# A change to a kernel

A Trainium2 kernel in raw Bass. Each change is traced through the code before it is run; then its result is given, and at the end why.

## The inputs

From the reference program:

~~~python
D_MODEL = 2048
BATCH = 1
SEQ = 512
DEPTH = 1
D_MIX = D_MODEL
W_POOL = D_MIX // 4
W_CONV = D_MIX // 4
W_DSA = D_MIX // 4
W_NSA = D_MIX - W_POOL - W_CONV - W_DSA
HEAD_DIM = 128
POOL_WINDOWS = (2, 4, 8, 16)
N_POOL_GROUPS = len(POOL_WINDOWS)
POOL_GROUP = W_POOL // N_POOL_GROUPS
CONV_WIDTH = 31
DSA_HEADS = W_DSA // HEAD_DIM
IDX_HEADS = 8
IDX_DIM = 64
DSA_TOPK_MAX = 256
NSA_HEADS = W_NSA // HEAD_DIM
NSA_CMP_BLOCK = 32
NSA_CMP_STRIDE = 16
NSA_SEL_BLOCK = 64
NSA_SEL_TOPK = 16
NSA_WINDOW = 512
Q_BLOCK = 128
D_FF = ((8 * D_MODEL + 3 * 256 - 1) // (3 * 256)) * 256
DN_ALPHA = (2 * DEPTH) ** 0.25
DN_BETA = (8 * DEPTH) ** -0.25
ATTN_SCALE = HEAD_DIM ** -0.5
IDX_SCALE = (IDX_HEADS * IDX_DIM) ** -0.5
IN_SIZES = (
    W_POOL,
    W_CONV, W_CONV,
    W_DSA, HEAD_DIM, HEAD_DIM,
    IDX_HEADS * IDX_DIM, IDX_DIM, IDX_HEADS,
    W_NSA,
    HEAD_DIM, HEAD_DIM,
    HEAD_DIM, HEAD_DIM,
    HEAD_DIM, HEAD_DIM,
    NSA_HEADS * 3,
)
def setup_inputs(seed: int = 0) -> dict:
    key = jax.random.key(seed)
    ks = jax.random.split(key, 24)
    L = DEPTH
    def nrm(k, shape, scale):
        return jax.random.normal(k, shape, jnp.float32) * scale
    return {
        'x': nrm(ks[0], (BATCH, SEQ, D_MODEL), 1.0),
        'w_in': nrm(ks[1], (L, D_MODEL, D_IN), D_MODEL ** -0.5),
        'w_out': nrm(ks[2], (L, D_MIX, D_MODEL), D_MIX ** -0.5 * DN_BETA),
        'pool_w': nrm(ks[3], (L, N_POOL_GROUPS, POOL_GROUP, POOL_GROUP), POOL_GROUP ** -0.5),
        'pool_scale': 1.0 + nrm(ks[4], (L, W_POOL), 0.1),
        'conv_w': nrm(ks[5], (L, CONV_WIDTH, W_CONV), CONV_WIDTH ** -0.5),
        'conv_b': nrm(ks[6], (L, W_CONV), 0.02),
        'conv_ln_g': 1.0 + nrm(ks[7], (L, W_CONV), 0.05),
        'conv_ln_b': nrm(ks[8], (L, W_CONV), 0.02),
        'conv_pw_w': nrm(ks[9], (L, W_CONV, W_CONV), W_CONV ** -0.5),
        'conv_pw_b': nrm(ks[10], (L, W_CONV), 0.02),
        'cmp_pos_k': nrm(ks[11], (L, NSA_CMP_BLOCK, HEAD_DIM), 0.1),
        'cmp_pos_v': nrm(ks[12], (L, NSA_CMP_BLOCK, HEAD_DIM), 0.1),
        'cmp_k_w1': nrm(ks[13], (L, NSA_CMP_BLOCK * HEAD_DIM, HEAD_DIM), (NSA_CMP_BLOCK * HEAD_DIM) ** -0.5),
        'cmp_k_w2': nrm(ks[14], (L, HEAD_DIM, HEAD_DIM), HEAD_DIM ** -0.5),
        'cmp_v_w1': nrm(ks[15], (L, NSA_CMP_BLOCK * HEAD_DIM, HEAD_DIM), (NSA_CMP_BLOCK * HEAD_DIM) ** -0.5),
        'cmp_v_w2': nrm(ks[16], (L, HEAD_DIM, HEAD_DIM), HEAD_DIM ** -0.5),
        'ln1_g': 1.0 + nrm(ks[17], (L, D_MODEL), 0.05),
        'ln1_b': nrm(ks[18], (L, D_MODEL), 0.02),
        'ln2_g': 1.0 + nrm(ks[19], (L, D_MODEL), 0.05),
        'ln2_b': nrm(ks[20], (L, D_MODEL), 0.02),
        'w_gate_up': nrm(ks[21], (L, D_MODEL, 2 * D_FF), D_MODEL ** -0.5),
        'w_down': nrm(ks[22], (L, D_FF, D_MODEL), D_FF ** -0.5 * DN_BETA),
    }
def setup_inputs(seed=0):
    import zlib
    import numpy as np
    out = dict(_drawn_inputs(seed))
    spreads = {}
    factors = {'conv_b': 8.0,
     'conv_ln_g': 6.256,
     'conv_ln_b': 24.303,
     'conv_pw_b': 8.0,
     'cmp_pos_k': 8.0,
     'cmp_pos_v': 7.445,
     'cmp_k_w1': 4.116,
     'cmp_k_w2': 4.119,
     'ln1_b': 2.731,
     'ln2_b': 2.875,
     'pool_scale': 3.813}
    for name, (base, spread) in spreads.items():
        noise = np.random.default_rng([zlib.crc32(name.encode()), seed]).standard_normal(out[name].shape)
        drawn = base * np.exp(spread * noise) if base else spread * noise
        out[name] = jnp.asarray(drawn.astype(out[name].dtype))
    for name, factor in factors.items():
        out[name] = (out[name] * factor).astype(out[name].dtype)
    return out
~~~

## The kernel

This version passes the check below. Parts that the changes do not touch are left out, as marked.

~~~python
from collections import namedtuple
from contextlib import ExitStack
import numpy as np
import concourse.bass as bass
from concourse import mybir
F32 = mybir.dt.float32
F32R = mybir.dt.float32r
ALU = mybir.AluOpType
ACT = mybir.ActivationFunctionType
AX = mybir.AxisListType
P = 128
SEQ = 512
D_MODEL = 2048
KT = D_MODEL // P
TT = SEQ // P
# ... lines 16 to 30 left out
SLAB = 2048
# ... lines 32 to 59 left out
X1_BANKS = [0, 1, 2, 3, 4, 5, 0, 1, 2, 3, 6, 7, 0, 1, 2, 3]
# ... lines 61 to 63 left out
GRAN = SLAB // 2
SHIFT = 8
HALF_TOKS = SEQ // 2
# ... lines 67 to 69 left out
S_ORDER = ("s1", "s2", "s4", "s3")
# ... lines 71 to 80 left out
def build(nc, x, x_t, w_in, w_out, pool_w, pool_scale, conv_w, conv_b, conv_ln_g, conv_ln_b, conv_pw_w,
          conv_pw_b, cmp_pos_k, cmp_pos_v, cmp_k_w1, cmp_k_w2, cmp_v_w1, cmp_v_w2, ln1_g, ln1_b,
          ln2_g, ln2_b, w_gate_up, w_down, out):
    with ExitStack() as ctx:
        def sb(name, shape, dt=F32, where=ctx):
            return where.enter_context(nc.sbuf_tensor(name, shape, dt))
        def sem(name):
            return ctx.enter_context(nc.semaphore(name))
        psum = ctx.enter_context(nc.psum_tensor("psum", [P, 8, SEQ], F32))
        eps = sb("eps", [P, 1])
        std = sb("std", [P, TT])
        w_room = sb("w_room", [P, 4 * SLAB + P + SHIFT], F32R)
        w_hi, w_lo = (w_room[:, SHIFT + at:SHIFT + at + 2 * SLAB].rearrange("p (s n) -> p s n", s=2)
                      for at in (0, 2 * SLAB + P))
        act = sb("act", [P, 2, KT, SEQ], F32R)
        act_hi, act_lo = act[:, 0, :, :], act[:, 1, :, :]
        raw = sb("raw", [P, 2, SLAB])
        stats = sb("stats", [P, TT, 4, 6])
        moments = sb("moments", [P, TT, 2])
        rstd = sb("rstd", [P, TT])
        shift = sb("shift", [P, TT])
        ident = sb("ident", [P, P])
        mixing = ExitStack()
        with mixing:
            def sbm(name, shape):
                return sb(name, shape, F32, mixing)
# ... lines 107 to 122 left out
            row_max = sbm("row_max", [P, RING])
            neg_max = sbm("neg_max", [P, RING])
            row_sum = sbm("row_sum", [P, RING])
            row_inv = sbm("row_inv", [P, RING])
            cmp_m = sbm("cmp_m", [P, 16])
            cmp_r = sbm("cmp_r", [P, 16])
        feed = ExitStack()
        feed_ctx = ctx.enter_context(feed)
# ... lines 131 to 145 stand in the diff
        first_norm = ExitStack()
# ... lines 147 to 152 stand in the diff
        ln2_gain = sb("ln2_gain", [P, D_MODEL], F32, feed)
        ln2_bias = sb("ln2_bias", [P, D_MODEL], F32, feed)
        gains, biases = (ln1_gain, ln2_gain), (ln1_bias, ln2_bias)
        x_raw = proj[:, 0:KT, :]
        vec_nat = sel[0:VEC_ROWS, 0:SEQ]
        pos_nat = sel[0:2 * CMP_BLOCK, SEQ:SEQ + P]
        later = cmp_p[:, 0:P]
        ones = cmp_p[:, P:2 * P]
# ... lines 161 to 167 left out
        spare_1, spare_2 = ((x_room[:, at:at + SLAB], x_room[:, at + SLAB:at + 2 * SLAB])
                            for at in (SHIFT, SHIFT + 2 * SLAB))
        late = [(x_room[:, at:at + GRAN], x_room[:, at + GRAN:at + 2 * GRAN]) for at in range(0, 8 * GRAN, 2 * GRAN)]
        raw_slot = [raw[:, i // 2, (i % 2) * GRAN:(i % 2 + 1) * GRAN] for i in range(4)] + \
            [raw_c[:, i, :] for i in range(2)]
        def ring_hi(at):
            r = at % 4
            return w_room[:, r * GRAN:r * GRAN + GRAN]
        def ring_lo(at):
            r = at % 4
            return w_room[:, P + (4 + r) * GRAN:P + (4 + r) * GRAN + GRAN]
        def h_part(j, part):
            return (h01, h23)[j // 2][:, part, j % 2, :]
        kh = KT // 2
        s_hi = {"s1": xs_1[:, :, 0, :], "s2": xs_2[:, :, 0, :], "s4": xs_4[:, :, 0, :],
# ... lines 183 to 189 stand in the diff
        hid = temps[:, 3:5, :].rearrange("p a n -> p (a n)")
        r1 = [psum[:, 4 + i, 0:HALF_TOKS] for i in range(2)]
        r2, r3 = psum[:, 6, 0:HALF_TOKS], psum[:, 7, 0:HALF_TOKS]
        pt_flat = pt[:, :, :].rearrange("p a b -> p (a b)")
        aux_weights = {"v0": proj[:, S_IQ:S_IQ + 4, :].rearrange("p k s -> p (k s)"), "v1": raw[:, 1, :],
                       "pool": pt_flat[:, 0:SEQ], "pw": pt_flat[:, SEQ:SEQ + SLAB]}
        raw_loaded = [sem(f"raw_loaded{i}") for i in range(2)]
        aux_loaded = {name: sem(f"aux_loaded_{name}") for name in aux_weights}
# ... lines 198 to 261 left out
        resid_loaded = sem("resid_loaded")
        ln_loaded = sem("ln_loaded")
        tile_done = sem("tile_done")
        tile_added = sem("tile_added")
        var_ready = sem("var_ready")
        std_done = sem("std_done")
        rstd_ready = sem("rstd_ready")
# ... lines 269 to 274 stand in the diff
        hid_ready = sem("hid_ready")
# ... lines 276 to 282 stand in the diff
        hi_ready = sem("hi_ready")
        lo_ready = sem("lo_ready")
        t_ready = sem("t_ready")
        gran_done = sem("gran_done")
        down_tile = sem("down_tile")
        tail_tile = sem("tail_tile")
        late_low = sem("late_low")
# ... lines 290 to 322 left out
        def _(sp):
            def load(slot, src, shape_k):
                dst = raw[:, slot, 0:shape_k * (SLAB // shape_k)].rearrange("p (k n) -> p k n", k=shape_k)
# ... lines 326 to 328 left out
            def half_slab(n, h):
                dst = raw[:, n, h * GRAN:(h + 1) * GRAN].rearrange("p (k n) -> p k n", n=P)
# ... lines 331 to 343 left out
            for n in (2, 3):
                sp.wait_ge(half_lo, n + 1)
                load(n % 2, win[:, :, C_IQ + n * P:C_IQ + (n + 1) * P], KT)
            sp.wait_ge(split_done, N_IKWG - 1)
            ikwg = raw[:, 0, 0:KT * (W_IKW + W_NG)].rearrange("p (k n) -> p k n", k=KT)
            nc.sync.dma_start(ikwg[:, :, 0:W_IKW], win[:, :, C_IK:C_IK + W_IKW]).then_inc(raw_loaded[0], 16)
            nc.sync.dma_start(ikwg[:, :, W_IKW:], win[:, :, C_NG:C_NG + W_NG]).then_inc(raw_loaded[0], 16)
            with sp.Fori(0, 4) as c:
                sp.wait_ge(split_done, 2 * c + (N_CONV - 1))
                load(1, win[:, :, bass.ds(c * P + C_G, P)], KT)
                sp.wait_ge(split_done, 2 * c + N_CONV)
                load(0, win[:, :, bass.ds(c * P + C_A, P)], KT)
            def pairs(count, first, column):
                with sp.Fori(0, count) as c:
                    sp.wait_ge(split_done, 2 * c + (first - 1))
                    load(1, win[:, :, bass.ds(c * (2 * P) + column, P)], KT)
                    sp.wait_ge(split_done, 2 * c + first)
                    load(0, win[:, :, bass.ds(c * (2 * P) + (column + P), P)], KT)
# ... lines 362 to 385 left out
            nc.sync.dma_start(acc[:, :, :], x_dram).then_inc(resid_loaded, 16)
            nc.sync.dma_start(ln1_gain[:, :], ln1_g.to_broadcast([P, D_MODEL])).then_inc(ln_loaded, 16)
            nc.sync.dma_start(ln1_bias[:, :], ln1_b.to_broadcast([P, D_MODEL])).then_inc(ln_loaded, 16)
# ... lines 389 to 392 left out
            def gate_up(first, chunk):
                for u in range(2):
                    sp.wait_ge(split_done, first + (u - 1))
                    load((u + 1) % 2, wgu[:, :, bass.ds(chunk * P + u * D_FF, P)], KT)
# ... lines 397 to 409 left out
            def load_down(slot, group, d):
                dst = raw_slot[slot].rearrange("p (k n) -> p k n", n=SEQ)
                n, half = d // 2, d % 2
                nc.sync.dma_start(dst, wdown[:, bass.ds(group * 4 + 2 * half, 2), n * SEQ:(n + 1) * SEQ])\
# ... lines 414 to 491 left out
            nc.sync.dma_start(ln2_gain[:, :], ln2_g.to_broadcast([P, D_MODEL])).then_inc(ln_loaded, 16)
            nc.sync.dma_start(ln2_bias[:, :], ln2_b.to_broadcast([P, D_MODEL])).then_inc(ln_loaded, 16)
            def store(i, ready, blocks):
                sp.wait_ge(y_ready[i], ready)
                cols = slice(blocks[0] * SEQ, (blocks[-1] + 1) * SEQ)
                nc.sync.dma_start(out_dram[:, i, cols], acc[:, i, cols]).then_inc(stored, 16)
# ... lines 498 to 503 left out
        def _(pool):
            nc.gpsimd.memset(ident[:, :], 0.0).then_inc(const_ready, 1)
            pool.wait_ge(const_ready, 1)
            nc.gpsimd.affine_select(out=ident[:, :], in_=ident[:, :], compare_op=ALU.not_equal, fill=1.0,
                                    base=0, pattern=[[-1, P]], channel_multiplier=1).then_inc(ident_ready, 1)
            def split(slot, loads, n, words=SLAB, dst=None, used=-1):
# ... lines 510 to 519 left out
                nc.gpsimd.tensor_tensor(lo, raw[:, slot, 0:words], hi.bitcast(F32), ALU.subtract)\
# ... lines 521 to 545 left out
            split(0, 48, N_IKWG, KT * (W_IKW + W_NG))
# ... lines 547 to 562 left out
            def split_piece(m, c):
                slot, cols = (m + 1) % 2, slice(c * SLAB // 4, (c + 1) * SLAB // 4)
# ... lines 565 to 571 left out
                nc.gpsimd.tensor_tensor(w_lo[:, slot, cols], raw[:, slot, cols],
                                        w_hi[:, slot, cols].bitcast(F32), ALU.subtract).then_inc(piece_lo, 1)
# ... lines 574 to 598 left out
            for piece in range(4):
                pool.wait_ge(hi_ready, first_tail + 2 * piece + 2)
                nc.gpsimd.tensor_tensor(late[piece][1], raw_slot[TAIL_SLOTS[4 + piece][0]],
                                        late[piece][0].bitcast(F32), ALU.subtract).then_inc(late_low, 1)
        @block.tensor
        def _(pe):
# ... lines 605 to 609 left out
            def feature_slab(bank, slot, ready, m=P):
                pe.wait_ge(split_done, ready)
                for k in range(KT):
                    cols = slice(k * m, (k + 1) * m)
                    mm = passes(psum[0:m, bank, :], w_hi[:, slot, cols], w_lo[:, slot, cols],
                                act_hi[:, k, :], act_lo[:, k, :], k == 0, k == KT - 1)
# ... lines 616 to 627 left out
            def part_slab(n, ks, done):
                for k in ks:
                    cols = slice(k * P, (k + 1) * P)
# ... lines 631 to 634 left out
                    mm = passes(psum[:, n % 2, :], w_hi[:, n % 2, cols], w_lo[:, n % 2, cols],
                                act_hi[:, k, :], act_lo[:, k, :], k == 0, k == KT - 1)
                if ks[-1] == KT - 1:
# ... lines 638 to 641 left out
            for n in range(2):
                part_slab(n, range(kh, KT), 2 + n)
            pe.wait_ge(bank_free[0], 1)
            part_slab(2, range(0, kh), 4)
            part_slab(2, range(kh, KT), 5)
# ... lines 647 to 649 left out
            for c in range(4):
                nc.tensor.transpose(psum[:, 7, c * VEC_ROWS:(c + 1) * VEC_ROWS],
                                    sel[0:VEC_ROWS, c * P:(c + 1) * P], ident[0:VEC_ROWS, 0:VEC_ROWS])
            nc.tensor.transpose(psum[:, 7, 4 * VEC_ROWS:4 * VEC_ROWS + 2 * CMP_BLOCK], pos_nat,
                                ident[0:2 * CMP_BLOCK, 0:2 * CMP_BLOCK]).then_inc(vec_t, 1)
# ... lines 655 to 657 left out
            for i in range(TT):
                mm = nc.tensor.transpose(psum[:, 6, i * width:(i + 1) * width],
                                         proj[0:width, S_IKWG, i * P:(i + 1) * P], ident[0:width, 0:width])
            mm.then_inc(iwg_t, 1)
            pe.wait_ge(ik_dup, 16)
            for e in range(3 * IDX_HEADS):
# ... lines 664 to 666 left out
                half = slice(64 * (h % 2), 64 * (h % 2) + 64)
                keys = proj[0:64, S_IKWG, 0:(i + 1) * P] if h % 2 == 0 else ik_high[:, 0:(i + 1) * P]
                nc.tensor.matmul(psum[:, 2 + e % 4, 0:(i + 1) * P], proj[half, S_IQ + h // 2, i * P:(i + 1) * P],
# ... lines 670 to 676 left out
            for v, slot in enumerate((S_DV, S_SV, S_WV)):
                copied(pe, SLAB_OF[slot])
                for j in range(TT):
                    mm = nc.tensor.transpose(psum[:, 4 + v, j * P:(j + 1) * P], proj[:, slot, j * P:(j + 1) * P],
                                             ident[:, :])
# ... lines 682 to 731 left out
            for kv in range(2):
                pe.wait_ge(cmp_pre_ready, kv + 1)
                mm = nc.tensor.matmul(psum[:, 0, P + kv * CMP_BLOCK:P + kv * CMP_BLOCK + N_CMP],
                                      cmp_pre[:, kv * P:(kv + 1) * P], ident[0:N_CMP, 0:N_CMP],
# ... lines 736 to 759 left out
            def turn(g):
# ... lines 761 to 766 left out
                for j in range(i + 1):
                    mm = nc.tensor.transpose(psum[:, 4 + g % 2, j * P:(j + 1) * P],
                                             proj[:, T_SLOTS[g % RING], j * P:(j + 1) * P], ident[:, :])
# ... lines 770 to 788 left out
            def out_tile(n, part, i, slab, last=None):
                toks, out_ap = slice(i * P, (i + 1) * P), psum[:, 4 * (n % 2) + i, :]
                w_h, w_l = slab
                for k in range(4):
                    t, cols = 4 * part + k, slice(k * SEQ, (k + 1) * SEQ)
# ... lines 794 to 798 left out
            for g in range(TURN_LAG, N_TILES + WEIGH_LAG):
# ... lines 800 to 815 left out
                if g == HEADS * TT:
                    pe.wait_ge(cmp_prob, 1)
                    for h in range(HEADS):
                        if h >= 2:
                            pe.wait_ge(cmp_t_ready, h - 1)
                        for i in range(TT):
                            e = h * TT + i
                            mm = nc.tensor.matmul(psum[0:N_CMP, h % 2, i * P:(i + 1) * P],
                                                  cmp_p[:, e * N_CMP:(e + 1) * N_CMP], ident[:, :],
# ... lines 825 to 843 left out
                mm = out_tile(3, 0, i, ring(FF0 - 4))
            mm.then_inc(slab_done, 1)
            def turn_x1(i):
                pe.wait_ge(x1_ready[i], 1)
                for q in range(4):
                    e = 4 * i + q
                    if e in (10, 11):
                        pe.wait_ge(tile_added, TILES0 + 12 + (e - 8) + 1)
                    elif e >= 6:
                        pe.wait_ge(x1_lo, e - 5)
                    elif e >= 4:
                        pe.wait_ge(tile_added, TILES0 + 12 + (e - 4) + 1)
                    for k in range(4):
                        mm = nc.tensor.transpose(psum[:, X1_BANKS[e], k * P:(k + 1) * P],
                                                 acc[:, i, (4 * q + k) * P:(4 * q + k + 1) * P], ident[:, :])
                    mm.then_inc(x1_t, 1)
            for i in range(TT):
                if i >= 2:
                    turn_x1(i - 2)
                parts = [(1, spare_2), (2, spare_1), (3, ring(FF0 - 3))]
                if i == TT - 1:
                    parts = parts[2:] + parts[:2]
                for e, (part, slab) in enumerate(parts):
                    if i == 0:
                        pe.wait_ge(split_done, FF0 - 3 + part)
                    mm = out_tile(3, part, i, slab, last=e == 2)
                    if i == TT - 1:
# ... lines 871 to 888 stand in the diff
                for v in range(2):
                    u = v if half == 0 else 1 - v
                    pe.wait_ge(split_done, FF0 + 1 + u)
                    for k in range(KT):
                        cols = slice(k * P, (k + 1) * P)
                        mm = passes(psum[:, 4 + u, toks], w_hi[:, 1 - u, cols], w_lo[:, 1 - u, cols],
# ... lines 895 to 912 stand in the diff
            early, after = slice(0, HALF_TOKS), slice(HALF_TOKS, SEQ)
            def product(ch, e, out_ap, mov_hi, mov_lo, opens):
                pe.wait_ge(lo_ready, ch.q + e + 1)
                stat_hi, stat_lo = ring_hi(ch.at + e), ring_lo(ch.at + e)
                for k in range(kh):
                    cols = slice(k * P, (k + 1) * P)
                    nc.tensor.matmul(out_ap, stat_hi[:, cols], mov_hi[:, k, :], start=opens and k == 0, stop=False,
                                     skip_group_check=not opens)
                    nc.tensor.matmul(out_ap, stat_hi[:, cols], mov_lo[:, k, :], start=False, stop=False,
                                     skip_group_check=not opens)
                    mm = nc.tensor.matmul(out_ap, stat_lo[:, cols], mov_hi[:, k, :], start=False, stop=k == kh - 1,
                                          skip_group_check=not opens)
                mm.then_inc(gran_done, 1)
            def chunk(ch, first=False):
                pe.wait_ge(c11_done, ch.m + 1)
# ... lines 928 to 946 stand in the diff
                pe.wait_ge(p67_copied, ch.m + 1)
                product(ch, 6, r2, act_hi[:, kh:KT, after], act_lo[:, kh:KT, after], False)
            def down_products(i, k, stat, w_h, w_l, col):
                toks, cols, out_ap = slice(i * P, (i + 1) * P), slice(col * SEQ, (col + 1) * SEQ), psum[:, stat, :]
                nc.tensor.matmul(out_ap, h_part(k, 0)[:, toks], w_h[:, cols], start=k == 0, stop=False)
                nc.tensor.matmul(out_ap, h_part(k, 1)[:, toks], w_h[:, cols], start=False, stop=False)
                return nc.tensor.matmul(out_ap, h_part(k, 0)[:, toks], w_l[:, cols], start=False, stop=k == 3)
            def down(g, pieces, ahead=0):
                for d in pieces:
                    n, half = d // 2, d % 2
# ... lines 957 to 959 left out
                    for i in range(TT):
                        if half == 0:
                            pe.wait_ge(tile_added, g * 16 + (4 * n + TILES0 + 12 + i + 1 + 16 * ahead))
                        for k in (2 * half, 2 * half + 1):
# ... lines 964 to 966 left out
                        elif half == 1:
# ... lines 968 to 1009 left out
        def _(act):
            def half_high(n, h):
                at = slice(h * GRAN, (h + 1) * GRAN)
                nc.scalar.copy(w_hi[:, n % 2, at], raw[:, n % 2, at]).then_inc(half_hi, 1)
            for j in range(4):
# ... lines 1015 to 1017 left out
                for k in range(4 * j, 4 * j + 4):
                    nc.scalar.copy(act_hi[:, k, :], x_raw[:, k, :]).then_inc(xt_hi, 1)
# ... lines 1020 to 1072 left out
            for v, slot in enumerate((S_DV, S_SV, S_WV)):
                act.wait_ge(v_t, v + 1)
                nc.scalar.copy(proj[:, slot, :], psum[:, 4 + v, :]).then_inc(v_nat, 1)
            for kv in range(2):
                act.wait_ge(aux_used, 2 * kv + 2)
                nc.scalar.copy(cmp_pre[:, kv * P:(kv + 1) * P], psum[0:N_CMP, kv, 0:P]).then_inc(cmp_pre_ready, 1)
# ... lines 1079 to 1113 left out
            for h in range(HEADS):
                cols = slice(h * TT * N_CMP, (h + 1) * TT * N_CMP)
                nc.scalar.activation(cmp_p[:, cols], cmp_p[:, cols], ACT.Exp, scale=SLOPES_NSA[h])\
                    .then_inc(cmp_exp, 1)
            def turned(g):
# ... lines 1119 to 1123 left out
                nc.scalar.copy(dst, psum[:, 4 + g % 2, 0:(i + 1) * P].rearrange("p (b s) -> p b s", s=P))\
                    .then_inc(pt_ready, 1)
            def head_out(u):
                if closes_head(u):
                    o = head_of(u)
                    act.wait_ge(pv_done, u + 1)
                    nc.scalar.copy(act_hi[:, MIX_ORDER[8 + o], :], psum[:, 6 + o % 2, :]).then_inc(mix_hi, 1)
# ... lines 1131 to 1136 left out
                    head_out((g - OUT_LAG) // TT)
            def deviation(i, half):
                act.wait_ge(var_ready, TT * half + i + 1)
                nc.scalar.activation(std[:, i:i + 1], moments[:, i, 1:2], ACT.Sqrt, bias=eps[:, :])\
                    .then_inc(std_done, 1)
            def x1_high(i):
                for q in range(4):
                    e = 4 * i + q
# ... lines 1145 to 1150 stand in the diff
                x1_high(i - 1)
            x1_high(TT - 1)
            def gate(j):
                act.wait_ge(slab_done, FF0 + 2 + j)
                if j == 1:
# ... lines 1156 to 1166 stand in the diff
                nc.scalar.copy(ring_hi(at), src).then_inc(hi_ready, 1)
            def chunk_high(ch, e):
                if e == 0:
                    act.wait_ge(block_loaded[2 + ch.par], ch.k1)
                elif e in (1, 2):
                    act.wait_ge(t_ready, ch.m * 4 + e)
                elif e == 3:
                    act.wait_ge(block_loaded[4], ch.k2)
# ... lines 1175 to 1184 left out
            def tail_high(d):
# ... lines 1186 to 1189 left out
                else:
                    nc.scalar.copy(late[d - 4][0], raw_slot[slot]).then_inc(hi_ready, 1)
# ... lines 1192 to 1194 left out
            def early_high(h, ready):
                act.wait_ge(h1_ready, ready)
                nc.scalar.copy(h_part(h, 0)[:, 0:HALF_TOKS], p6_temp).then_inc(hid_hi, 1)
            def after_high(h, ready):
                act.wait_ge(h2_ready, ready)
                nc.scalar.copy(h_part(h, 0)[:, HALF_TOKS:SEQ], p67_temp).then_inc(hid_hi, 1)
            def chunk(ch, following, earlier=None, held=False):
                act.wait_ge(gran_done, ch.q + 1)
                nc.scalar.copy(p1_temp[ch.par], r1[ch.par]).then_inc(p1_copied, 1)
# ... lines 1204 to 1207 left out
                nc.scalar.copy(p5_temp, r3).then_inc(p5_copied, 1)
# ... lines 1209 to 1211 left out
                nc.scalar.copy(p6_temp, r2).then_inc(p6_copied, 1)
# ... lines 1213 to 1217 left out
                nc.scalar.copy(p67_temp, r2).then_inc(p67_copied, 1)
# ... lines 1219 to 1227 left out
                nc.scalar.activation(p1_temp[ch.par], p1_temp[ch.par], ACT.Silu).then_inc(g2_ready, 1)
                following(3)
            def down(g, held, following):
                for d in range(8):
                    act.wait_ge(gran_done, g * PER_GROUP + (DOWN_AT + d + 1))
                    if d < 4:
                        down_high(g, d + 4)
                    else:
# ... lines 1236 to 1253 stand in the diff
            residual(2)
            residual(3)
            act.wait_ge(slab_done, FF0 + 4)
            chunk_high(c2, 2)
            chunk_high(c2, 3)
            act.wait_ge(h2_ready, 1)
            nc.scalar.copy(h_part(1, 0)[:, 0:HALF_TOKS], p6_temp).then_inc(hid_hi, 1)
            s_high_parts(3)
# ... lines 1262 to 1276 left out
        def _(ve):
# ... lines 1278 to 1282 left out
            def half_low(n, h, count):
                at = slice(h * GRAN, (h + 1) * GRAN)
                ve.wait_ge(half_hi, count)
                nc.vector.tensor_tensor(w_lo[:, n % 2, at], raw[:, n % 2, at], w_hi[:, n % 2, at].bitcast(F32),
                                        ALU.subtract).then_inc(half_lo, 1)
            for j in range(4):
                half_low(j % 2, j // 2, j + 1)
                for k in range(4 * j, 4 * j + 4):
                    ve.wait_ge(xt_hi, k + 1)
                    nc.vector.tensor_tensor(act_lo[:, k, :], x_raw[:, k, :], act_hi[:, k, :].bitcast(F32), ALU.subtract)\
# ... lines 1293 to 1317 left out
            for e in range(3 * IDX_HEADS):
# ... lines 1319 to 1323 left out
                if h > 0:
                    ve.wait_ge(relu_used, e)
                    nc.vector.scalar_tensor_tensor(out=score, in0=relu_ring[:, e % 6, 0:w], scalar=weight,
                                                   in1=score, op0=ALU.mult, op1=ALU.add).then_inc(relu_used, 1)
# ... lines 1328 to 1331 left out
            for i in range(1, TT):
# ... lines 1333 to 1337 left out
                link(nc.vector.tensor_tensor(diagonal, diagonal, later[:, :], ALU.add))
# ... lines 1339 to 1343 left out
                link(nc.vector.tensor_tensor(score, score, dist[:, SEQ - w:SEQ], ALU.add))
            for c in range(4):
# ... lines 1346 to 1349 left out
                link(nc.vector.tensor_scalar(y[:, 1:], h_in[:, 0:SEQ - 1], vecs[:, c, tap:tap + 1],
                                             vecs[:, c, V_CB:V_CB + 1], ALU.mult, ALU.add))
                for tap in range(CONV_WIDTH - 2):
                    s = CONV_WIDTH - 1 - tap
                    link(nc.vector.scalar_tensor_tensor(out=y[:, s:], in0=h_in[:, 0:SEQ - s],
                                                        scalar=vecs[:, c, tap:tap + 1], in1=y[:, s:],
                                                        op0=ALU.mult, op1=ALU.add))
# ... lines 1357 to 1359 left out
                nc.vector.scalar_tensor_tensor(out=proj[:, CONV_OUT[c], :], in0=h_in, scalar=vecs[:, c, tap:tap + 1],
                                               in1=y, op0=ALU.mult, op1=ALU.add).then_inc(conv_out, 1)
            for g in range(4):
# ... lines 1363 to 1367 left out
                for s in range(g + 1):
                    step, dst = 2 ** s, bufs[s % 2]
                    nc.vector.tensor_copy(dst[:, 0:step], src[:, 0:step])
                    link(nc.vector.tensor_tensor(dst[:, step:], src[:, step:], src[:, 0:SEQ - step], ALU.add))
# ... lines 1372 to 1375 left out
                link(nc.vector.tensor_tensor(u[:, 0:win - 1], head, u[:, 0:win - 1], ALU.subtract))
                nc.vector.scalar_tensor_tensor(out=u[:, win - 1:], in0=src[:, win - 1:], scalar=1.0 / win,
                                               in1=u[:, win - 1:], op0=ALU.mult, op1=ALU.subtract)\
# ... lines 1379 to 1381 left out
            link(nc.vector.tensor_tensor(tmp_a, proj[:, CONV_OUT[0], :], proj[:, CONV_OUT[1], :], ALU.add))
            link(nc.vector.tensor_tensor(tmp_a, tmp_a, proj[:, CONV_OUT[2], :], ALU.add))
            nc.vector.tensor_tensor(tmp_a, tmp_a, proj[:, CONV_OUT[3], :], ALU.add).then_inc(channel_sum, 1)
            ve.wait_ge(mean_done, 1)
            for c in range(4):
                y = proj[:, CONV_OUT[c], :]
                nc.vector.tensor_tensor(y, y, psum[:, 2, :], ALU.subtract).then_inc(centred, 1)
            for c in range(1, 4):
                ve.wait_ge(squared, c + 1)
                ins = nc.vector.tensor_tensor(squares[:, 0, :], squares[:, 0, :], squares[:, c, :], ALU.add)
# ... lines 1392 to 1396 left out
            for kv, slot in enumerate((S_CK, S_CV)):
# ... lines 1398 to 1400 left out
                for a in range(2):
                    rows = slice(CMP_STRIDE * a, CMP_STRIDE * (a + 1))
                    at = pos[:, kv * CMP_BLOCK + CMP_STRIDE * a:kv * CMP_BLOCK + CMP_STRIDE * (a + 1)]
                    nc.vector.tensor_tensor(dst[:, rows, 0:N_CMP], src[:, :, a:a + N_CMP],
                                            at.unsqueeze(2).to_broadcast([P, CMP_STRIDE, N_CMP]),
                                            ALU.add).then_inc(blk_ready, 1)
# ... lines 1407 to 1413 left out
            def mix_lo(m, bank, **affine):
                lo, hi = act_lo[:, MIX_ORDER[m], :], act_hi[:, MIX_ORDER[m], :].bitcast(F32)
                ve.wait_ge(mix_hi, m + 1)
                if affine:
                    ins = nc.vector.scalar_tensor_tensor(out=lo, in0=psum[:, bank, :], in1=hi, op1=ALU.subtract,
                                                         **affine)
                else:
                    ins = nc.vector.tensor_tensor(lo, psum[:, bank, :], hi, ALU.subtract)
                ins.then_inc(mix_split, 1)
            def branch_lo(m):
# ... lines 1424 to 1426 left out
                else:
                    mix_lo(m, MIX_BANKS[m], scalar=vecs[:, chunk - 4, V_PB:V_PB + 1], op0=ALU.add)
            def add_distance(g):
# ... lines 1430 to 1438 left out
                nc.vector.tensor_tensor_reduce(out=proj[:, T_SLOTS[g % RING], 0:w], in0=psum[:, 2 + g % 2, 0:w], in1=d,
                                               scale=1.0, scalar=PICKED, op0=ALU.add, op1=ALU.max,
# ... lines 1441 to 1471 left out
            link(nc.vector.tensor_tensor(flat, psum[:, 0, 0:16 * N_CMP].rearrange("p (h e) -> p h e", h=HEADS),
                                         cmp_dist[:, :].unsqueeze(1).to_broadcast([P, HEADS, TT * N_CMP]), ALU.add))
            link(nc.vector.tensor_reduce(cmp_m[:, :], rows, AX.X, ALU.max))
            link(nc.vector.tensor_scalar(cmp_m[:, :], cmp_m[:, :], 0.1 * MASKED, None, ALU.max))
            nc.vector.tensor_tensor(rows, rows, cmp_m[:, :].unsqueeze(2).to_broadcast([P, 16, N_CMP]), ALU.subtract)\
# ... lines 1477 to 1479 left out
            def compressed_probs():
                ve.wait_ge(cmp_exp, HEADS)
                link(nc.vector.tensor_reduce(cmp_r[:, :], rows, AX.X, ALU.add))
# ... lines 1483 to 1505 left out
            def add_out(n, i):
                cols = acc[:, i, n * SEQ:(n + 1) * SEQ]
                tile_ready(ve, n, N_IN + 4 * n + 3, i)
                nc.vector.scalar_tensor_tensor(out=cols, in0=cols, scalar=ALPHA, in1=psum[:, 4 * (n % 2) + i, :],
                                               op0=ALU.mult, op1=ALU.add).then_inc(tile_added, 1)
                ve.wait_ge(tile_added, TILES0 + 4 * n + i + 1)
                link(nc.vector.bn_stats(stats[:, i, n, :], cols))
            def add_down(g, n, i):
                cols = acc[:, i, n * SEQ:(n + 1) * SEQ]
# ... lines 1515 to 1518 left out
                nc.vector.tensor_tensor(cols, cols, psum[:, i, :], ALU.add).then_inc(tile_added, 1)
            def add_tail(i, n, bank, tiles, count):
                cols = acc[:, i, n * SEQ:(n + 1) * SEQ]
                ve.wait_ge(tail_tile, tiles)
                nc.vector.tensor_tensor(cols, cols, psum[:, bank, :], ALU.add).then_inc(tile_added, 1)
# ... lines 1524 to 1528 left out
            def rstd_of(i, half):
                ve.wait_ge(std_done, TT * half + i + 1)
# ... lines 1531 to 1534 left out
            def centre(i, cols, count, half):
                ve.wait_ge(var_ready, count)
                y = acc[:, i, cols]
                link(nc.vector.scalar_tensor_tensor(out=y, in0=y, scalar=moments[:, i, 0:1],
                                                    in1=gains[half][:, cols], op0=ALU.subtract, op1=ALU.mult))
            def scale_and_shift(i, cols, count, done, half):
                ve.wait_ge(rstd_ready, count)
                y = acc[:, i, cols]
                nc.vector.scalar_tensor_tensor(out=y, in0=y, scalar=rstd[:, i:i + 1], in1=biases[half][:, cols],
                                               op0=ALU.mult, op1=ALU.add).then_inc(done[i], 1)
            def x1_split(i):
# ... lines 1546 to 1552 stand in the diff
            ve.wait_ge(resid_loaded, 16)
            for n in range(3):
                for i in range(TT):
                    add_out(n, i)
            ve.wait_ge(ln_loaded, 32)
            for i in range(TT):
                add_out(3, i)
                moments_of(i)
                centre(i, slice(0, D_MODEL), i + 1, 0)
                rstd_of(i, 0)
                scale_and_shift(i, slice(0, D_MODEL), i + 1, x1_ready, 0)
# ... lines 1564 to 1584 stand in the diff
            def chunk_low(ch, e):
                b11, b12, b22, b21 = raw_slot[2 + ch.par], raw_slot[ch.par], raw_slot[4], raw_slot[5]
                low(ch.q + e, ring_hi(ch.at + e), ring_lo(ch.at + e), (b11, b11, b11, b22, b12, b21, b11)[e])
                if e == 0:
                    ve.wait_ge(block_loaded[ch.par], ch.k1)
                    nc.vector.tensor_tensor(b11, b12, b11, ALU.subtract).then_inc(t_ready, 1)
                elif e == 1:
                    ve.wait_ge(block_loaded[4], ch.k2)
                    nc.vector.tensor_tensor(b11, b22, b11, ALU.subtract).then_inc(t_ready, 1)
                    nc.vector.tensor_tensor(b12, b22, b12, ALU.subtract).then_inc(t_ready, 1)
                elif e == 2:
                    ve.wait_ge(block_loaded[5], ch.k2)
                    nc.vector.tensor_tensor(b11, b21, b11, ALU.subtract).then_inc(t_ready, 1)
# ... lines 1598 to 1600 left out
            def tail_low(d):
                hi, lo = ring_hi(CHUNK_AT[1] + 7 + d), ring_lo(CHUNK_AT[1] + 7 + d)
                ve.wait_ge(hi_ready, first_tail + 2 * d + 1)
                nc.vector.tensor_tensor(lo, raw_slot[TAIL_SLOTS[d][0]], hi.bitcast(F32), ALU.subtract)\
                    .then_inc(lo_ready, 1)
            def early_low(h, count):
                ve.wait_ge(hid_hi, count)
                nc.vector.tensor_tensor(h_part(h, 1)[:, 0:HALF_TOKS], p6_temp,
                                        h_part(h, 0)[:, 0:HALF_TOKS].bitcast(F32), ALU.subtract).then_inc(hid_lo, 1)
            def after_low(h, count):
                ve.wait_ge(hid_hi, count)
                nc.vector.tensor_tensor(h_part(h, 1)[:, HALF_TOKS:SEQ], p67_temp,
                                        h_part(h, 0)[:, HALF_TOKS:SEQ].bitcast(F32), ALU.subtract).then_inc(hid_lo, 1)
            def chunk(ch, following, earlier=None, held=False):
# ... lines 1615 to 1621 left out
                nc.vector.tensor_tensor(p6_temp, p6_temp, p1, ALU.add).then_inc(p16_ready, 1)
# ... lines 1623 to 1625 left out
                nc.vector.tensor_tensor(p6_temp, r3, p6_temp, ALU.add).then_inc(c12_done, 1)
                following(0)
                ve.wait_ge(p67_copied, ch.m + 1)
                nc.vector.tensor_tensor(p67_temp, p67_temp, p1, ALU.add).then_inc(p167_ready, 1)
                ve.wait_ge(p5_copied, ch.m + 1)
                ve.wait_ge(p167_ready, ch.m + 1)
                nc.vector.tensor_tensor(p67_temp, p67_temp, p5_temp, ALU.add).then_inc(c22_ready, 1)
# ... lines 1633 to 1638 left out
                nc.vector.tensor_tensor(p1, r2, p1, ALU.add).then_inc(c21_done, 1)
# ... lines 1640 to 1645 left out
            def down(g, held, following):
                ve.wait_ge(scaled, TT)
                for d in range(8):
                    if d % 2 == 1:
                        for i in range(TT):
                            add_down(g, d // 2, i)
                    if d < 4:
                        down_low(g, d + 4)
                    else:
# ... lines 1655 to 1676 stand in the diff
            ve.wait_ge(slab_done, FF0 + 4)
            ve.wait_ge(silu_done, 2)
            ve.wait_ge(hid_lo, 2)
            nc.vector.tensor_tensor(hid, psum[:, 7, :], silu_g, ALU.mult).then_inc(h2_ready, 1)
            ve.wait_ge(h2_ready, 1)
            nc.vector.sem_inc(c12_done, 1)
            nc.vector.sem_inc(c21_done, 1)
            chunk_low(c2, 2)
            chunk_low(c2, 3)
            s_low_parts(3)
# ... lines 1687 to 1700 left out
            for e in range(16):
# ... lines 1702 to 1705 left out
                if n == 3:
                    moments_of(i)
                    width = SEQ if i == TT - 1 else D_MODEL
                    for at in range(0, D_MODEL, width):
                        cols = slice(at, at + width)
# ... lines 1711 to 1717 left out
def kernel(**inputs):
# ... lines 1719 to 1722 left out
    by_feature = inputs["x"][0].T.reshape(KT, P, SEQ).transpose(1, 0, 2)
# ... lines 1724 to 1728 left out
    out = nc.dram_tensor("out", (1, SEQ, D_MODEL), F32, kind="ExternalOutput").ap()
# ... lines 1730 to 1732 left out
~~~

## The check

Each version is built for the chip and then run in the instruction-level simulator with its race detector on. The run must end, and the outputs must be finite and agree with the reference within bounds. A version can fail by a data race, a semaphore race, a deadlock, NaN or inf, wrong values, a read of memory that it has not written, or a refusal by the build. The simulator fills memory that was never written with NaN and refuses most reads of bytes that still belong to an earlier tile.

## Change 1, to the kernel above

~~~diff
--- before.py
+++ after.py
@@ -131,15 +131,19 @@
         acc = sb("acc", [P, TT, D_MODEL], F32, feed)
         raw_c = sb("raw_c", [P, 2, GRAN], F32, feed)
         temps = sb("temps", [P, 5, HALF_TOKS], F32, feed)
+        a12_scope = ExitStack()
+        with a12_scope:
+            a12 = sb("a12", [P, KT // 2, HALF_TOKS], F32, a12_scope)
         h01 = sb("h01", [P, 2, 2, SEQ], F32R, feed)
-        s_scope = ExitStack()
-        with s_scope:
-            s_nat = sb("s_nat", [P, 2, GRAN], F32, s_scope)
+        a11_scope = ExitStack()
+        with a11_scope:
+            a11 = sb("a11", [P, KT // 2, HALF_TOKS], F32, a11_scope)
         h23 = sb("h23", [P, 2, 2, SEQ], F32R, feed)
-        s2_scope = ExitStack()
-        with s2_scope:
-            below_s2 = sb("below_s2", [P, 2 * SLAB + SHIFT], F32, s2_scope)
-            s2_nat = sb("s2_nat", [P, 2, GRAN], F32, s2_scope)
+        a2_scope = ExitStack()
+        with a2_scope:
+            below_a2 = sb("below_a2", [P, 2 * SLAB + SHIFT], F32, a2_scope)
+            a21 = sb("a21", [P, KT // 2, HALF_TOKS], F32, a2_scope)
+            a22 = sb("a22", [P, KT // 2, HALF_TOKS], F32, a2_scope)
         x_room = sb("x_room", [P, 4 * SLAB + SHIFT], F32R, feed)
         xs_1, xs_2 = (x_room[:, SHIFT + at:SHIFT + at + 2 * SLAB].rearrange("p (k a n) -> p k a n", a=2, n=HALF_TOKS)
                       for at in (0, 2 * SLAB))
@@ -147,6 +151,9 @@
         with first_norm:
             ln1_gain = sb("ln1_gain", [P, D_MODEL], F32, first_norm)
             ln1_bias = sb("ln1_bias", [P, D_MODEL], F32, first_norm)
+        s2_scope = ExitStack()
+        with s2_scope:
+            s2 = sb("s2", [P, KT // 2, HALF_TOKS], F32, s2_scope)
         s4_scope = ExitStack()
         with s4_scope:
             xs_4 = sb("xs_4", [P, KT // 2, 2, HALF_TOKS], F32R, s4_scope)
@@ -183,7 +190,7 @@
                 "s3": act_hi[:, 0:kh, HALF_TOKS:SEQ]}
         s_lo_part = {"s1": xs_1[:, :, 1, :], "s2": xs_2[:, :, 1, :], "s4": xs_4[:, :, 1, :],
                      "s3": act_lo[:, 0:kh, HALF_TOKS:SEQ]}
-        s_source = {"s1": s_nat, "s2": s2_nat, "s4": s_nat, "s3": s_nat}
+        s_source = {"s1": a22, "s2": s2, "s4": a12, "s3": a11}
         p1_temp = [temps[:, i, :] for i in range(2)]
         p5_temp, p6_temp, p67_temp = (temps[:, i, :] for i in (2, 3, 4))
         silu_g = temps[:, 1:3, :].rearrange("p a n -> p (a n)")
@@ -269,6 +276,7 @@
         x1_ready = [sem(f"x1_ready{i}") for i in range(TT)]
         x1_t = sem("x1_t")
         x1_hi = sem("x1_hi")
+        x1_kept = sem("x1_kept")
         x1_lo = sem("x1_lo")
         scaled = sem("scaled")
         silu_done = sem("silu_done")
@@ -276,7 +284,6 @@
         hid_hi = sem("hid_hi")
         hid_lo = sem("hid_lo")
         s_natural = sem("s_natural")
-        s_t = sem("s_t")
         s_high = sem("s_high")
         s_low = sem("s_low")
         block_loaded = [sem(f"block_loaded{i}") for i in range(6)]
@@ -871,18 +878,6 @@
                         mm.then_inc(slab_done, 1)
                     elif e == 2:
                         mm.then_inc(tile_done, 1)
-            def turn_s(e):
-                source = s_source[S_ORDER[e]]
-                for t in range(2):
-                    pe.wait_ge(s_natural, 2 * e + t + 1)
-                    for q in range(2):
-                        b = 2 * t + q
-                        if e > 0:
-                            pe.wait_ge(s_low, 4 * (e - 1) + b + 1)
-                        for k in range(4):
-                            mm = nc.tensor.transpose(psum[:, b, k * P:(k + 1) * P],
-                                                     source[:, t, (4 * q + k) * P:(4 * q + k + 1) * P], ident[:, :])
-                        mm.then_inc(s_t, 1)
             for half in range(2):
                 pe.wait_ge(x1_lo, 8 * half + 8)
                 toks = slice(half * half_toks, (half + 1) * half_toks)
@@ -895,18 +890,15 @@
                                     act_hi[:, k, toks], act_lo[:, k, toks], k == 0, k == KT - 1)
                         if half == 0 and (v, k) in ((0, 1), (1, KT // 2 - 1)):
                             turn_x1(2 + v)
-                        if half == 1 and v == 1 and k == KT // 2 - 1:
-                            turn_s(0)
                     if half == 1:
                         mm.then_inc(slab_done, 1)
+            pe.wait_ge(x1_kept, 4 * TT)
             for u in range(2):
                 pe.wait_ge(split_done, FF0 + 3 + u)
                 for k in range(KT):
                     cols = slice(k * P, (k + 1) * P)
                     mm = passes(psum[:, 6 + u, :], w_hi[:, u, cols], w_lo[:, u, cols],
                                 act_hi[:, k, :], act_lo[:, k, :], k == 0, k == KT - 1)
-                    if (u, k) in ((0, 1), (0, 12), (1, 3)):
-                        turn_s({(0, 1): 1, (0, 12): 2, (1, 3): 3}[u, k])
                 mm.then_inc(slab_done, 1)
             pe.wait_ge(hid_ready, 1)
             nc.tensor.sem_inc(c11_done, 2)
@@ -928,19 +920,19 @@
                 product(ch, 0, r1[ch.par], act_hi[:, 0:kh, early], act_lo[:, 0:kh, early], True)
                 pe.wait_ge(c12_done, ch.m + 1)
                 if first:
-                    pe.wait_ge(s_low, 4)
+                    pe.wait_ge(s_low, 2)
                 product(ch, 1, r3, s_hi["s1"], s_lo_part["s1"], True)
                 pe.wait_ge(c21_done, ch.m + 1)
                 if first:
-                    pe.wait_ge(s_low, 8)
+                    pe.wait_ge(s_low, 4)
                 product(ch, 2, r2, s_hi["s2"], s_lo_part["s2"], True)
                 pe.wait_ge(p5_copied, ch.m + 1)
                 if first:
-                    pe.wait_ge(s_low, 12)
+                    pe.wait_ge(s_low, 6)
                 product(ch, 3, r3, s_hi["s4"], s_lo_part["s4"], False)
                 pe.wait_ge(p6_copied, ch.m + 1)
                 if first:
-                    pe.wait_ge(s_low, 16)
+                    pe.wait_ge(s_low, 8)
                 product(ch, 4, r2, s_hi["s3"], s_lo_part["s3"], False)
                 pe.wait_ge(p1_copied, ch.m + 1)
                 product(ch, 5, r1[ch.par], act_hi[:, kh:KT, early], act_lo[:, kh:KT, early], False)
@@ -1145,6 +1137,13 @@
                     act.wait_ge(x1_t, e + 1)
                     nc.scalar.copy(act_hi[:, 4 * q:4 * q + 4, i * P:(i + 1) * P],
                                    psum[:, X1_BANKS[e], :].rearrange("p (k s) -> p k s", k=4)).then_inc(x1_hi, 1)
+                for q in range(4):
+                    kept = ((a11, a12), (a21, a22))[i // 2][q // 2]
+                    if i == TT - 1:
+                        act.wait_ge(x1_lo, 4 * i + q + 1)
+                    nc.scalar.copy(kept[:, 4 * (q % 2):4 * (q % 2) + 4, (i % 2) * P:(i % 2 + 1) * P],
+                                   psum[:, X1_BANKS[4 * i + q], :].rearrange("p (k s) -> p k s", k=4))\
+                        .then_inc(x1_kept, 1)
             deviation(0, 0)
             for i in range(1, TT):
                 deviation(i, 0)
@@ -1156,11 +1155,13 @@
                     act.wait_ge(hid_ready, 1)
                 nc.scalar.activation(silu_g, psum[:, 4 + 2 * j, :], ACT.Silu).then_inc(silu_done, 1)
             def s_high_parts(e):
-                for b in range(4):
-                    t, q = b // 2, b % 2
-                    act.wait_ge(s_t, 4 * e + b + 1)
-                    nc.scalar.copy(s_hi[S_ORDER[e]][:, 4 * q:4 * q + 4, t * P:(t + 1) * P],
-                                   psum[:, b, :].rearrange("p (k s) -> p k s", k=4)).then_inc(s_high, 1)
+                name = S_ORDER[e]
+                act.wait_ge(s_natural, (2, 6, 8, 6)[e])
+                if e in (1, 2):
+                    act.wait_ge(s_low, 2 * e)
+                for t in range(2):
+                    ks = slice(4 * t, 4 * t + 4)
+                    nc.scalar.copy(s_hi[name][:, ks, :], s_source[name][:, ks, :]).then_inc(s_high, 1)
             def residual(i):
                 nc.scalar.mul(acc[:, i, :], acc[:, i, :], ALPHA).then_inc(scaled, 1)
             def high(at, src):
@@ -1236,18 +1237,16 @@
                         following(d - 4)
                 early_high(held.h, held.m + 1)
                 after_high(held.h, held.m + 2)
+            s_high_parts(0)
+            s_high_parts(1)
             gate(0)
-            s_high_parts(0)
+            s_high_parts(2)
             act.wait_ge(hid_ready, 1)
+            act.wait_ge(s_low, 6)
             nc.scalar.copy(h_part(0, 0), hid).then_inc(hid_hi, 2)
-            act.wait_ge(s_t, 8)
-            act.wait_ge(s_natural, 6)
-            s_high_parts(1)
-            s_high_parts(2)
             gate(1)
             c2 = chunk_of(0, 0)
             chunk_high(c2, 0)
-            act.wait_ge(s_natural, 8)
             residual(0)
             residual(1)
             chunk_high(c2, 1)
@@ -1546,7 +1545,10 @@
                 for q in range(4):
                     e = 4 * i + q
                     here = (slice(None), slice(4 * q, 4 * q + 4), slice(i * P, (i + 1) * P))
-                    ve.wait_ge(x1_hi, e + 1)
+                    if i < TT - 1:
+                        ve.wait_ge(x1_kept, e + 1)
+                    else:
+                        ve.wait_ge(x1_hi, e + 1)
                     nc.vector.tensor_tensor(act_lo[here],
                                             psum[:, X1_BANKS[e], :].rearrange("p (k s) -> p k s", k=4),
                                             act_hi[here].bitcast(F32), ALU.subtract).then_inc(x1_lo, 1)
@@ -1564,21 +1566,18 @@
                 if i > 0:
                     x1_split(i - 1)
             x1_split(TT - 1)
-            def combine(e, out_nat, in0, in1, op):
+            def combine(e, out, in0, in1, op):
                 for t in range(2):
-                    nc.vector.tensor_tensor(out_nat[:, t, :], in0(t), in1(t), op).then_inc(s_natural, 1)
-            def first_half(i):
-                return acc[:, i, 0:GRAN]
-            def second_half(i):
-                return acc[:, i, GRAN:D_MODEL]
+                    ks = slice(4 * t, 4 * t + 4)
+                    nc.vector.tensor_tensor(out[:, ks, :], in0[:, ks, :], in1[:, ks, :], op).then_inc(s_natural, 1)
+                ve.wait_ge(s_natural, 2 * e + 2)
             def s_low_parts(e):
                 name = S_ORDER[e]
-                for b in range(4):
-                    t, q = b // 2, b % 2
-                    here = (slice(None), slice(4 * q, 4 * q + 4), slice(t * P, (t + 1) * P))
-                    ve.wait_ge(s_high, 4 * e + b + 1)
-                    nc.vector.tensor_tensor(s_lo_part[name][here], psum[:, b, :].rearrange("p (k s) -> p k s", k=4),
-                                            s_hi[name][here].bitcast(F32), ALU.subtract).then_inc(s_low, 1)
+                for t in range(2):
+                    ks = slice(4 * t, 4 * t + 4)
+                    ve.wait_ge(s_high, 2 * e + t + 1)
+                    nc.vector.tensor_tensor(s_lo_part[name][:, ks, :], s_source[name][:, ks, :],
+                                            s_hi[name][:, ks, :].bitcast(F32), ALU.subtract).then_inc(s_low, 1)
             def low(q, hi, lo, src):
                 ve.wait_ge(hi_ready, q + 1)
                 nc.vector.tensor_tensor(lo, src, hi.bitcast(F32), ALU.subtract).then_inc(lo_ready, 1)
@@ -1655,22 +1654,19 @@
                         following(d - 4)
                 early_low(held.h, held.m * 2 + 5)
                 after_low(held.h, held.m * 2 + 6)
-            combine(0, s_nat, lambda t: first_half(2 + t), lambda t: second_half(2 + t), ALU.add)
-            ve.wait_ge(s_natural, 2)
-            combine(1, s2_nat, lambda t: s_nat[:, t, :], first_half, ALU.subtract)
+            ve.wait_ge(x1_kept, 4 * TT)
+            combine(0, a22, a21, a22, ALU.add)
+            combine(1, s2, a22, a11, ALU.subtract)
+            combine(2, a11, a11, a21, ALU.subtract)
+            combine(3, a12, a12, s2, ALU.subtract)
             s_low_parts(0)
-            ve.wait_ge(s_t, 4)
-            ve.wait_ge(s_natural, 4)
-            combine(2, s_nat, second_half, lambda t: s2_nat[:, t, :], ALU.subtract)
+            s_low_parts(1)
             ve.wait_ge(slab_done, FF0 + 2)
             ve.wait_ge(silu_done, 1)
             nc.vector.tensor_tensor(hid, psum[:, 5, :], silu_g, ALU.mult).then_inc(hid_ready, 1)
-            s_low_parts(1)
+            s_low_parts(2)
             ve.wait_ge(hid_hi, 2)
             nc.vector.tensor_tensor(h_part(0, 1), hid, h_part(0, 0).bitcast(F32), ALU.subtract).then_inc(hid_lo, 2)
-            ve.wait_ge(s_t, 12)
-            combine(3, s_nat, first_half, lambda t: first_half(2 + t), ALU.subtract)
-            s_low_parts(2)
             c2 = chunk_of(0, 0)
             chunk_low(c2, 0)
             chunk_low(c2, 1)
~~~

### Trace

1. The hunks, in order.
- Scopes: `a12` under `h01`, `a11` under `h23`, `below_a2`/`a21`/`a22` under `x_room`. `s_nat` and `s2_nat` go.
- `s2` is opened after `first_norm`, ahead of `xs_4`.
- `s_source` maps s1 to `a22`, s2 to `s2`, s4 to `a12`, s3 to `a11`.
- Semaphore `x1_kept` is added and `s_t` removed.
- PE: `turn_s` and its calls go. `pe.wait_ge(x1_kept, 4 * TT)` is added before banks 6 and 7. The first chunk's `s_low` waits become 2, 4, 6, 8.
- ACT: `x1_high` also copies each turned bank to a kept quadrant. `s_high_parts` reads SBUF, and its call order changes.
- DVE: `x1_split` waits on `x1_kept` for i < 3. `combine` and `s_low_parts` work on SBUF tensors, with a new order.

2. Addresses. `a12` is 8*256*4 = 8192 bytes, equal to `h01` (2*2*512*4). `a11` likewise equals `h23`. `below_a2` is 4104*4 = 16416, then `a21` 16416..24608 and `a22` 24608..32800. `x_room` is 8200*4 = 32800, so no scope outgrows its cover. `xs_1` lies at 32..16416, clear of both, while `xs_2` lies at 16416..32800, on top of both. `s2` starts where `ln1_gain` did, as does `xs_4` (16 KiB), so `s2` is under the first half of `xs_4`. Space does not grow.

3. Do the kept copies hold the right quadrants? For i=0, q=0: `a11`, k 0..3, tokens 0..127. For i=1, q=3: `a12`, k 4..7, tokens 128..255. For i=3, q=2: `a22`, k 0..3, tokens 128..255. Each source bank is viewed as [P, 4, 128], which matches the destination. All four quadrants are filled by 16 copies before `ve.wait_ge(x1_kept, 4 * TT)`.

4. Can ACT's kept read meet DVE's read in one bank? The Trainium skill's PSUM page counts even two reads by different engines as a collision. For i < 3, DVE waits for `x1_kept >= e + 1`, so e=0 is read after ACT's last read of bank 0. ACT then reads e=1 in bank 1. For i=3, DVE waits for `x1_hi >= 13..16`, and ACT reads again only after `act.wait_ge(x1_lo, 4 * i + q + 1)`. Every bank passes ACT, DVE, ACT, or ACT, ACT, DVE. Closed.

5. Does PE overwrite a bank before its kept read? e=6 takes bank 0 after `x1_lo >= 1`, which is after kept 1. e=8 takes bank 2 after `x1_lo >= 3`. e=12 takes bank 0, last used by e=6, after `x1_lo >= 7`; e=15 takes bank 3, last used by e=9, after `x1_lo >= 10`. Banks 4 and 5 (e=4, 5) are reused in half 0 after `x1_lo >= 8`. Banks 6 and 7 (e=10, 11) come after 16. Banks 0..3 of the last tile are read by ACT after `x1_lo`, and PE reaches the down products only beyond `x1_kept >= 16`.

6. Does `x1_split` still know that `act_hi` is written? It waits on `x1_kept` e+1, whose copy stands after all four high copies of tile i on ACT. The skill gives ScalarE a strict FIFO, and an increment attached to an engine instruction fires on its completion. The high copy of that e is earlier in that FIFO. Closed.

7. Can the new waits close a cycle? DVE at i=1 reaches `x1_split(0)` needing kept 1..4. ACT gets there after `deviation(1)`, whose `var_ready` 2 is already posted. It needs `x1_t` 1..4, from PE at its i=2, where e=0..3 wait only for `x1_ready[0]`. PE's e=6 at i=3 waits `x1_lo` 1, which DVE gives there. DVE at i=2 needs kept 5..8, hence `x1_t` 8, hence `x1_lo` 2. PE in half 0 needs `x1_lo` 8, from that split, then for e=10, 11 `tile_added` of tiles 2 and 3, posted by DVE before `x1_split(2)`. e=15 needs only `x1_lo` 10. ACT's last highs need no `x1_lo`, so DVE's final split runs and ACT's kept waits 13..16 follow. No cycle.

8. Who owned the kept bytes before? `a21`/`a22` cover `spare_2`, read by PE in the part-1 out tiles. The first write there is at e=8, after `x1_t >= 12` (the four highs), and `turn_x1(2)` stands after every out tile. The skill says matmuls complete in program order. `a11`/`a12` are written from i=0, while out tiles 2 and 3 still run. Those read `act`, the ring in `w_room`, and `x_room`, none of which overlap. Attention data at those offsets was consumed before the tile that leads to `x1_ready[0]`: `x1_t` orders PE and DVE work ahead of it. The names of mixing tensors at these offsets are left out, so the remaining readers cannot be listed.

9. Arithmetic. Old: s1 = a21 + a22, s2 = s1 - a11, s4 = a12 - s2, s3 = a11 - a21. New: `combine(0, a22, a21, a22, ADD)` leaves s1 in `a22`. `combine(1, s2, a22, a11)` is s1 - a11. `combine(2, a11, a11, a21)` is s3. `combine(3, a12, a12, s2)` is s4. `a11` is overwritten only after combine 1 read it (`s_natural` 4 waited). `s_source` agrees. Since s3 is produced third and s4 fourth, waits (2, 6, 8, 6) for s1, s2, s4, s3 match.

10. Is `xs_2` written over live `a21`/`a22`? Their last readers are combine 2 (`a21`) and both s1 splits (`a22`). ACT waits `s_natural` 6 and `s_low` 2. DVE's low part for s2 waits `s_high` 3 and 4, after that. `xs_4` over `s2`: last readers are combine 3, s2's highs and lows. ACT waits 8 and `s_low` 4. `s2` over `ln1_gain`: `centre` is a `link`ed op on DVE itself. `ln1_bias` under `xs_4` was last read before `x1_ready[3]`, which reaches ACT through `x1_t`.

11. `h01` over `a12`: ACT waits `s_low` 6, DVE's last read of s4, before writing `h_part(0, 0)`. `h_part(1, 0)` comes later. `h23` over `a11`: its hidden parts follow the first chunk's results, which DVE makes after `s_low_parts(3)`, and ACT's own copy stands earlier. s3's destination `act_hi[:, 0:kh, 256:512]` is still guarded by `slab_done` FF0+4 on both engines.

12. Tail order. DVE: combines, lows 0 and 1, hid, low 2, then `hid_hi` 2. ACT: highs 0 and 1, gate 0, high 2, `hid_ready`, `s_low` 6, copy. High 1 needs low 0, which needs only high 0. High 2 needs low 1, which stands before DVE's slab wait. Low 2 needs high 2, which does not wait for hid. PE's slab FF0+2 needs none of these. No cycle.

13. Removed waits. `s_t` guarded the banks and sources of `turn_s`, both gone. `s_natural` 8 before `residual(0)` guarded reads of `acc` by the combines, which no longer read it. PE's transposes of `acc` are behind `x1_t` 16. PE's 2, 4, 6, 8 match two increments per matrix in order s1, s2, s4, s3. Omitted lines might name `s_t` or an old count, but nothing printed does.

14. Weighing. No printed line gives a fault. The riskiest access is ACT's write of `xs_2` over `a21`/`a22`, closed by `act.wait_ge(s_natural, (2, 6, 8, 6)[e])` with `act.wait_ge(s_low, 2 * e)`. Next is the second PSUM read beside DVE's, closed by the `x1_kept` and `x1_lo` waits. The forecast is that the version passes, the residue being a race in mixing memory under `a11`/`a12`.

Verdict before the run: it passes the check (chance of passing: 86 in 100).

### Result

The version passed the check. It also gave the right result on a Trainium2 chip.

## Why change 1 passed

A near version failed with a data race:

~~~text
PsumBankConflict: PSUM bank conflict (core 0): DVE READ(psum) and the earlier Activation READ(psum) both use PSUM bank 0, partitions 0-31, and nothing orders them: the earlier instruction is Activation instruction #216 and engine DVE is only synchronized with Activation instructions through #212.
Prior Instruction I-6290 : ACT TensorCopy out=[dt.float32@a11_set:[[2048, 128], [256, 4], [1, 128]]] in=[dt.float32@psum_set:[[4096, 128], [1, 512]]]  update:S[x1_kept]++1
[cut]
~~~

From that version to this one:

~~~diff
--- before.py
+++ after.py
@@ -859,5 +859,4 @@
                     elif e >= 6:
                         pe.wait_ge(x1_lo, e - 5)
-                        pe.wait_ge(x1_kept, e - 5)
                     elif e >= 4:
                         pe.wait_ge(tile_added, TILES0 + 12 + (e - 4) + 1)
@@ -882,6 +881,4 @@
             for half in range(2):
                 pe.wait_ge(x1_lo, 8 * half + 8)
-                if half == 0:
-                    pe.wait_ge(x1_kept, 8)
                 toks = slice(half * half_toks, (half + 1) * half_toks)
                 for v in range(2):
@@ -1143,4 +1140,6 @@
                 for q in range(4):
                     kept = ((a11, a12), (a21, a22))[i // 2][q // 2]
+                    if i == TT - 1:
+                        act.wait_ge(x1_lo, 4 * i + q + 1)
                     nc.scalar.copy(kept[:, 4 * (q % 2):4 * (q % 2) + 4, (i % 2) * P:(i % 2 + 1) * P],
                                    psum[:, X1_BANKS[4 * i + q], :].rearrange("p (k s) -> p k s", k=4))\
@@ -1547,5 +1546,8 @@
                     e = 4 * i + q
                     here = (slice(None), slice(4 * q, 4 * q + 4), slice(i * P, (i + 1) * P))
-                    ve.wait_ge(x1_hi, e + 1)
+                    if i < TT - 1:
+                        ve.wait_ge(x1_kept, e + 1)
+                    else:
+                        ve.wait_ge(x1_hi, e + 1)
                     nc.vector.tensor_tensor(act_lo[here],
                                             psum[:, X1_BANKS[e], :].rearrange("p (k s) -> p k s", k=4),
~~~

The most fragile place is the second read of each turned bank. ACT first copies it to `act_hi`, then again into `a11`, `a12`, `a21` or `a22`, while DVE reads the same bank in `x1_split`. The Trainium skill's PSUM page (rules on bank collisions) makes two engines on one bank and quadrant a collision, reads against reads included, and the message enforces that.

The near version had only `ve.wait_ge(x1_hi, e + 1)`. The message names the pair: ACT #216, a `TensorCopy` into `a11` that updates `x1_kept`, and a DVE READ of bank 0 ordered only through #212. That fits a tile whose four high copies come first and whose first kept copy is the fifth instruction. Its PE waits on `x1_kept` ordered PE against ACT, not DVE.

Here `ve.wait_ge(x1_kept, e + 1)` for `i < TT - 1` puts DVE behind both ACT reads. For the last tile DVE follows `x1_hi`, and ACT reads again only after `act.wait_ge(x1_lo, 4 * i + q + 1)`. Since DVE now reads last in the earlier tiles, `pe.wait_ge(x1_lo, e - 5)` also covers the kept read, so PE needs no separate `x1_kept` wait for them. `pe.wait_ge(x1_kept, 4 * TT)` covers the last tile.

The trace in hindsight. The forecast was right. Step 4 decided it: it asked whether ACT's kept read could meet DVE's in one bank and closed it with the lines the near version lacked. Step 5 adds the PE side and step 7 the absence of a cycle.

Step 14 ranked the `xs_2` write first and the PSUM read second, while the near run failed on the latter. Step 8 left readers of mixing memory under `a11` and `a12` open because those names are left out, and step 13 left omitted uses of `s_t` open. The build and the race detector settle both for this version.

To carry over. When a change adds a second read of a PSUM bank that another engine also reads, check that the two reads are ordered in every tile, and that PE's wait before reusing the bank follows whichever read comes last.
